# A change to a kernel

A Trainium2 kernel in raw Bass. Each change is traced through the code before it is run; then its result is given, and at the end why.

## The inputs

From the reference program:

~~~python
D_MODEL = 1024
BATCH = 1
SEQ = 256
DEPTH = 1
DEC_BATCH = 8
DEC_SEQ = 1
PAST_LEN = 2048
PAGE_SIZE = 128
D_MIX = D_MODEL
CONV_CH = D_MIX // 2
CONV_WIDTH = 31
GDN_HEADS = 4
GDN_DK = 128
GDN_DV = 128
GDN_QK = GDN_HEADS * GDN_DK
GDN_V = GDN_HEADS * GDN_DV
QKV_CH = 2 * GDN_QK + GDN_V
SHORT_CONV = 4
GDN_CHUNK = 64
N_MEM = 256
X_HEADS = 4
X_HEAD_DIM = D_MODEL // X_HEADS
N_EXPERTS = 32
TOP_K = 4
D_EXPERT = D_MODEL
SWIGLU_LIMIT = 7.0
SWIGLU_ALPHA = 1.702
NORM_EPS = 1e-6
OFF_QKV = 2 * CONV_CH
OFF_Z = OFF_QKV + QKV_CH
OFF_A = OFF_Z + GDN_V
OFF_B = OFF_A + GDN_HEADS
P_IN = OFF_B + GDN_HEADS
kernel_name = 'hymba_conformer_gdn_moe_step'
~~~

The reference program's inputs, by name, type and shape:

~~~text
x_prompt: float32 [1, 256, 1024]
mem_prompt: float32 [1, 256, 1024]
x_sample: float32 [8, 1, 1024]
state_conformer_conv: float32 [1, 8, 30, 512]
state_gdn_conv: float32 [1, 8, 3, 1536]
state_gdn: float32 [1, 8, 4, 128, 128]
cache_mem_k: float32 [1, 8, 256, 4, 256]
cache_mem_v: float32 [1, 8, 256, 4, 256]
w_in: float32 [1, 1024, 3080]
b_glu: float32 [1, 1024]
w_dw: float32 [1, 31, 512]
b_dw: float32 [1, 512]
ln_g: float32 [1, 512]
ln_b: float32 [1, 512]
w_sc: float32 [1, 4, 1536]
a_log: float32 [1, 4]
dt_bias: float32 [1, 4]
g_onorm: float32 [1, 128]
w_out: float32 [1, 1024, 1024]
g_mix: float32 [1, 1024]
g_xattn: float32 [1, 1024]
g_mem: float32 [1, 1024]
w_xq: float32 [1, 1024, 1024]
w_mk: float32 [1, 1024, 1024]
w_mv: float32 [1, 1024, 1024]
w_xo: float32 [1, 1024, 1024]
g_moe: float32 [1, 1024]
w_router: float32 [1, 1024, 32]
b_router: float32 [1, 32]
w_gu: float32 [1, 32, 1024, 2048]
b_gu: float32 [1, 32, 2048]
w_dn: float32 [1, 32, 1024, 1024]
b_dn: float32 [1, 32, 1024]
g_final: float32 [1024]
~~~

## The kernel

This version passes the check below. Parts that the changes do not touch are left out, as marked.

~~~python
import math
from contextlib import ExitStack
import concourse.bass as bass
from concourse import mybir
ALU = mybir.AluOpType
ACT = mybir.ActivationFunctionType
AX = mybir.AxisListType
F32 = mybir.dt.float32
I32 = mybir.dt.int32
U32 = mybir.dt.uint32
P = 128
def pre_moe_jobs(levels, sample_groups):
# ... lines 13 to 47 left out
    jobs += [("s_attn", 1), ("attn", 6), ("attn", 7), ("s_attn_t",)]
    jobs += [("xo", d) for d in range(8)]
    jobs += [("logits",), ("moe_norm",), ("logits_t",), ("h_tok", 0), ("h_tok", 1)] + [("h_tok", i) for i in range(2, 6)]
    jobs += [("position",)]
    return jobs
def bass_hymba_step(nc, a, outs):
# ... lines 54 to 57 left out
    TP = x_prompt.shape[1]
    TS = x_sample.shape[0]
    T = TP + TS
    D = x_prompt.shape[2]
    KT = D // P
    NT = TP // P
    H = st_gdn.shape[2]
    BH = TS * H
    E = w_gu.shape[1]
# ... lines 67 to 76 left out
    SLOTS = 64
    RANKED = SLOTS - x_sample.shape[0]
# ... lines 79 to 82 left out
    NG = BH // GROUP
    ROWS = [(0, 0, P), (1, P, P), (2, TP, TS)]
    with ExitStack() as ctx:
        def sb(name, shape, dt=F32):
            t = ctx.enter_context(nc.sbuf_tensor(name, shape, dt))
            return t[tuple(slice(None) for _ in shape)]
        sems = {}
        def sem(name):
            if name not in sems:
                sems[name] = ctx.enter_context(nc.semaphore(name))
            return sems[name]
# ... lines 94 to 112 left out
        def wait_filled(eng, *key):
            eng.wait_ge(sem(f"filled{job(key) % 8}"), uses(key))
        def wait_drained(eng, *key):
            eng.wait_ge(sem(f"drained{job(key) % 8}"), uses(key))
        ring = sb("ring", [P, 12, 2048])
        region_m = sb("region_m", [P, 8192])
        region_p = sb("region_p", [P, 10560])
        scratch = ring[:, 8:12, :].rearrange("p s n -> p (s n)")
        def carve(base, at, n, dims=None, **sizes):
            v = base[:, at:at + n]
            return v.rearrange(dims, **sizes) if dims else v
        ident = sb("ident", [P, P])
        tri = sb("tri", [P, P])
# ... lines 126 to 144 stand in the diff
        x_tok = carve(region_m, 0, 3 * D, "p (t d) -> p t d", t=3)
        x_sq = carve(region_m, 3 * D, 3 * D, "p (t d) -> p t d", t=3)
        u_raw = carve(region_p, 0, QF * (HS + T), "p (f t) -> p f t", f=QF)
        qkv = carve(region_p, 3204, QF * T, "p (f t) -> p f t", f=QF)
        rows = carve(region_p, 3204, 2 * P, "p (a n) -> p a n", a=2)
        glu = carve(region_p, 6372, CF * (HC + T), "p (f t) -> p f t", f=CF)
        conv = carve(region_p, 7548, CF * T, "p (f t) -> p f t", f=CF)
        zg = carve(region_p, 8604, H * T, "p (f t) -> p f t", f=H)
        masks = carve(region_p, 9660, LEVELS * P, "p (l n) -> p l n", l=LEVELS)
        short_rows = scratch[0:TS * HS, 0:QF * P]
        short_hist = carve(scratch, 1536, QF * TS * HS, "p (f b j) -> p f b j", f=QF, b=TS)
        mix_sq = mix
# ... lines 157 to 164 left out
        s_state = [carve(base, 0, BH * P // 2, "p (c n) -> p c n", c=BH // 2) for base in (region_p, scratch)]
# ... lines 166 to 169 left out
        memT = carve(region_m, 0, KT * NMEM, "p (c t) -> p c t", c=KT)
        mkT = carve(region_m, 2048, KT * NMEM, "p (c t) -> p c t", c=KT)
        mem_tok = carve(region_p, 3204, 2 * D, "p (t d) -> p t d", t=2)
        mk_tok = carve(region_m, 4096, 2 * D, "p (t d) -> p t d", t=2)
        mv_tok = carve(region_m, 6144, 2 * D, "p (t d) -> p t d", t=2)
        qT = carve(region_p, 0, KT * T, "p (c t) -> p c t", c=KT)
        oT = carve(region_p, 2112, KT * T, "p (c t) -> p c t", c=KT)
        probs = carve(region_p, 4224, 2048, "p (t h m) -> p t h m", t=NT, h=XH)
        pT = carve(region_p, 6272, 2048, "p (h u t) -> p h u t", h=XH, u=2)
        q_bc = carve(region_p, 6272, 4096, "p (s n) -> p s n", s=4)
# ... lines 180 to 186 stand in the diff
        qk_s = rn[:, 1, P:P + 64].rearrange("p (m f j) -> p m f j", m=2, f=2 * H)
        v_s = rn[:, 1, P + 64:P + 64 + BH]
        s_prod = [carve(region_p, 2112 + 512 * m, 512) for m in range(2)]
        v_blocks = carve(region_p, 5252, 8 * P, "p (r n) -> p r n", r=8)
        s_pr = mix[0:BH, 0, 0:NMEM]
        q_s = mix[0:TS, 2:6, :].rearrange("p a b -> p (a b)")[:, 0:D]
        s_attn_rows = mix[:, 2:4, :].rearrange("p a b -> p (a b)")[:, 0:512]
        s_pT = mix[:, 6:8, :].rearrange("p a b -> p (a b)")[:, 0:2 * TS * BH].rearrange("p (m b c) -> p m b c", m=2, b=TS)
        x2_sq = carve(region_p, 2112, KT * T)
        x3_sq = carve(region_p, 0, KT * T)
        g_bc = mix.rearrange("p a b -> p (a b)")[:, 0:D]
        final = [banks[:, 1024:2048], banks[:, 3072:4096]]
        final_s = banks[:, 0:256]
        g_s = mix.rearrange("p a b -> p (a b)")[:, D:D + 256]
        xs_pad = rn.rearrange("p a b -> p (a b)")[:, 0:256].rearrange("p (d b) -> p d b", d=KT)
        ys = sig.rearrange("p a b -> p (a b)")[:, 0:256]
        sq_s = sig.rearrange("p a b -> p (a b)")[:, 256:512]
        sq_p = hT.rearrange("p a b -> p (a b)")
        h_tok = carve(region_p, 0, 3 * D, "p (t d) -> p t d", t=3)
        y_out = carve(region_p, 0, 3 * D, "p (t d) -> p t d", t=3)
# ... lines 207 to 216 left out
        sel = carve(region_p, 4000, 3 * SLOTS, "p (t s) -> p t s", t=3)
        gsel = carve(region_p, 4192, 3 * P, "p (t s) -> p t s", t=3)
        scat = carve(region_p, 4576, T)
        one_hot = carve(region_p, 4840, SLOTS)
# ... lines 221 to 227 left out
        act_t = carve(region_p, 8488, 512, "p (c m) -> p c m", c=4)
        bias_sb = carve(region_p, 9000, D)
        n_quads_i = sb("n_quads_i", [P, 1], I32)
        last_quad_i = sb("last_quad_i", [P, 1], I32)
        last_item_i = sb("last_item_i", [P, 1], I32)
        q_scratch = nc.dram_tensor("q_scratch", (TS, D), F32, kind="Internal").ap()
        PR = {}
        at = 0
        for name, n in (("mix", 8), ("xattn", 8), ("mem", 8), ("moe", 8), ("b_glu", 8),
# ... lines 237 to 241 left out
        def pcol(name, i):
            return par[:, 0, PR[name] + i:PR[name] + i + 1]
        def dw(tap, f):
            return par[:, 1, tap * CF + f:tap * CF + f + 1]
# ... lines 246 to 283 left out
        LAST = [("qkv", 3), ("qkv", 7), ("qkv", 11), ("z", 3), ("glu_b", 3), ("glu_a", 3), ("mk", 1), ("mk", 3),
                ("mv", 1), ("w_out", 3), ("w_out", 7), ("xq", 3), ("xq", 7), ("mv", 3), ("xo", 3), ("xo", 7)]
        def wslot(g):
            return ring[:, 2 * (g % 4):2 * (g % 4) + 2, :].rearrange("p s n -> p (s n)").rearrange(
                "p (k n) -> p k n", k=KT)
        block = ctx.enter_context(nc.Block())
        PIECES = 6
        NSLOT = 8
        UNROLL = 4
        def piece_src(e, s):
# ... lines 294 to 313 stand in the diff
        def _(sp):
            sp.dma_start(x_tok[:, 0, :], x_prompt[0, 0:P, :]).then_inc(sem("x0_in"), 16)
            sp.dma_start(x_tok[0:TS, 2, :], x_sample[:, 0, :]).then_inc(sem("xs_in"), 16)
            for k, s in ((0, "group0a"), (4, "group0")):
                sp.dma_start(wslot(0)[:, k:k + 4, :], w_in[0, k * P:(k + 4) * P, GROUPS[0][2]:GROUPS[0][2] + 512].rearrange(
                    "(k p) n -> p k n", p=P)).then_inc(sem(s), 16)
            sp.dma_start(wab[:, :, 0:2 * H], w_in[0, :, 3072:3080].rearrange("(k p) n -> p k n", p=P)).then_inc(
                sem("wab_in"), 16)
            sp.dma_start(short_rows, st_short[0].rearrange("b j c -> (b j) c")).then_inc(sem("short_in"), 16)
            sp.dma_start(dtb, dt_bias[0:1, :].to_broadcast([P, H])).then_inc(sem("ab_par"), 16)
            sp.dma_start(alog, a_log[0:1, :].to_broadcast([P, H])).then_inc(sem("ab_par"), 16)
            def load_kv(i):
# ... lines 326 to 339 left out
                src = (cache_k if i < TS else cache_v)[0, i % TS].rearrange("(t p) h d -> p t (h d)", p=P)
                sp.dma_start(kv[i % NKV], src).then_inc(sem(f"kv{i % NKV}"), 16)
            def param(row0, n, src):
                sp.dma_start(rows[row0:row0 + n, 0, :], src).then_inc(sem("param_in"), 16)
            for g, (_, w, c0) in enumerate(GROUPS):
# ... lines 345 to 360 left out
                    sp.dma_start(s_state[0], half[0]).then_inc(sem("s_state_in"), 16)
                    for c in range(NT):
                        wait_drained(sp, "qk", c)
                    sp.dma_start(s_state[1], half[1]).then_inc(sem("s_state_in"), 16)
                    wait_drained(sp, "k_tok", 1)
                    sp.dma_start(mem_tok, mem_prompt[0].rearrange("(t p) d -> p t d", p=P)).then_inc(sem("mem_in"), 16)
                if g >= 4:
                    wait_filled(sp, *LAST[g - 4])
                if g:
# ... lines 370 to 376 stand in the diff
                    wait_filled(sp, "s_attn", 1)
                elif n == 6:
                    for d in range(8):
# ... lines 380 to 405 stand in the diff
                sp.dma_start(g_s[32 * j:32 * (j + 1), :], src).then_inc(sem("g_bc_in"), 16)
            for t, r0, m in ROWS[0:NT]:
                sp.wait_ge(sem("y_rows_out"), t + 1)
                sp.dma_start(y_prompt[0, r0:r0 + P, :], y_out[:, t, :]).then_inc(sem("y_stored"), 16)
            sp.wait_ge(sem("ys_out"), 1)
            store_sample(sp, 3)
            sp.wait_ge(sem("y_stored"), 16 * (NT + 4))
        @block.gpsimd
        def _(pool):
# ... lines 415 to 424 left out
            pool.iota(iota[:, :], [[0, 2], [1, SLOTS]], 1, 0, allow_small_or_imprecise_dtypes=True).then_inc(
                sem("const0"), 1)
            pool.wait_ge(sem("const0"), 1)
            pool.memset(iota[:, :].rearrange("p (u s) -> p u s", u=2)[:, :, RANKED:SLOTS], -1e6)
# ... lines 429 to 454 left out
            pool.iota(iota_s, [[0, 2], [1, SLOTS]], 1, 0, allow_small_or_imprecise_dtypes=True).then_inc(
# ... lines 456 to 482 left out
            for b in range(TS):
                if b >= 4:
                    pool.wait_ge(sem("k_used"), b - 3)
                pool.dma_start(q_bc[:, b % 4, :], q_scratch[b:b + 1, :].to_broadcast([P, D])).then_inc(
# ... lines 487 to 493 left out
            pool.dma_start(bias_sb[0:E, :], b_gu[0, :, 0:D]).then_inc(sem("biases_in"), 16)
            pool.dma_start(bias_sb[E:2 * E, :], b_gu[0, :, D:2 * D]).then_inc(sem("biases_in"), 16)
# ... lines 496 to 498 left out
        def _(pe):
            def project(key, g, f, src, width, ready=None):
# ... lines 501 to 506 left out
                for k in range(KT):
# ... lines 508 to 511 left out
                    m = pe.matmul(ps(key)[:, 0:width], w[:, k, f * P:(f + 1) * P], src[:, k, 0:width],
                                  start=(k == 0), stop=(k == KT - 1))
# ... lines 514 to 528 left out
            def narrow(key, w, ready):
                open_bank(pe, key)
                for k in range(KT):
                    ready(k)
                    j = k % 4
                    m = pe.matmul(ps(key)[j * E:(j + 1) * E, 0:T], w[:, k, :], hT[:, k, :], start=(k < 4),
                                  stop=(k >= 4))
                filled(m, key)
            def fold_rows(key, src, n):
                open_bank(pe, key)
                wait_drained(pe, src)
                pe.wait_ge(sem("fold"), 1)
                for t, r0, m in ROWS:
                    ins = pe.matmul(ps(key)[0:m, n * t:n * t + n], folded[:, r0:r0 + m], fold[:, 0:n], start=True,
                                    stop=True)
                filled(ins, key)
            BUSY = {("x_t", 0): (4, 4), ("x_t", 2): (1, 1), ("x_t", 4): (1, 1), ("x_t", 6): (1, 1), ("x_root",): (3, 1),
                    ("qkv", 0): (4, 1), ("s_attn_t",): (1, 4), ("xo", 0): (3, 4)}
# ... lines 547 to 551 left out
            for key in sorted(JOB, key=JOB.get):
# ... lines 553 to 597 left out
                elif kind == "qkv":
                    project(key, key[1] // 4, key[1] % 4, hT, T, lambda k: pe.wait_ge(sem("h_mix"), k + 1))
                elif kind == "z":
                    project(key, 3, key[1], hT, T)
                elif kind == "glu_b":
                    project(key, 4, key[1], hT, T)
                elif kind == "glu_a":
                    project(key, 5, key[1], hT, T)
# ... lines 606 to 614 left out
                elif kind in ("decay_row", "beta_row"):
                    c = key[1]
                    src = (inv_x if kind == "decay_row" else inv_t)[c]
                    open_bank(pe, key)
                    pe.wait_ge(sem(kind), c + 1)
                    filled(pe.matmul(ps(key)[:, :], ones[:, :], src.rearrange("p h n -> p (h n)"), start=True,
# ... lines 621 to 716 left out
                elif kind == "s_decay":
                    open_bank(pe, key)
                    pe.wait_ge(sem("s_rhs"), 1)
                    filled(pe.matmul(ps(key)[:, 0:2 * BH], ones[0:TS, :], s_rhs[0:TS, :], start=True, stop=True), key)
                elif kind == "s_kq":
                    open_bank(pe, key)
                    pe.wait_ge(sem("s_kq"), 1)
                    filled(pe.matmul(ps(key)[:, 0:BH], ones[:, :], s_kq[:, :], start=True, stop=True), key)
                elif kind in ("s_krow", "s_vrow"):
                    open_bank(pe, key)
                    pe.wait_ge(sem("k_pad" if kind == "s_krow" else "v_pad"), 1)
                    src = k_pad if kind == "s_krow" else v_pad
                    filled(pe.transpose(ps(key)[:, 0:P], src.rearrange("p j r -> p (j r)"), ident[:, :]), key)
# ... lines 730 to 740 left out
                elif kind == "s_rd":
                    open_bank(pe, key)
                    pe.wait_ge(sem("pick"), 1)
                    rd = ps(key)[:, 0:2 * BH].rearrange("p (b h k) -> p b h k", b=TS, h=H)
# ... lines 745 to 766 left out
                elif kind in ("mk", "mv"):
# ... lines 768 to 771 left out
                    for k in range(KT):
                        wait_drained(pe, "mem_t", k)
                        ins = pe.matmul(ps(key)[:, :], memT[:, k, t * P:(t + 1) * P], wslot(g)[:, k, :],
                                        start=(k == 0), stop=(k == KT - 1))
# ... lines 776 to 786 left out
                elif kind == "o_norm":
# ... lines 788 to 790 left out
                    filled(pe.matmul(ps(key)[:, 0:T], ones[:, :], mix[:, h, :], start=True, stop=True), key)
# ... lines 792 to 822 left out
                elif kind == "w_out":
# ... lines 824 to 826 left out
                    project(key, 9 + key[1] // 4, key[1] % 4, mix, T)
                elif kind == "x_norm":
                    token_sums(key, x2_sq, "x2_sum", 4)
                elif kind == "xq":
                    project(key, 11 + key[1] // 4, key[1] % 4, hT, T)
                elif kind == "q_s":
# ... lines 833 to 835 left out
                    for k in range(KT):
                        pe.wait_ge(sem("h_xattn"), k + 1)
                        for h in range(XH):
                            c0 = (h % 2) * XD
                            ins = pe.matmul(ps(key)[32 * h:32 * h + TS, 0:XD], hT[:, k, TP:T],
                                            wslot(11 + h // 2)[:, k, c0:c0 + XD], start=(k == 0), stop=(k == KT - 1))
# ... lines 842 to 875 left out
                elif kind == "s_score_t":
                    open_bank(pe, key)
                    pe.wait_ge(sem("k_used"), TS)
                    for m in range(2):
                        ins = pe.transpose(ps(key)[0:BH, m * P:(m + 1) * P], s_sc[:, m, :], ident[:, :])
                    filled(ins, key)
                elif kind == "s_prob_t":
                    open_bank(pe, key)
                    pe.wait_ge(sem("s_probs"), 1)
                    for m in range(2):
                        ins = pe.transpose(ps(key)[:, m * BH:(m + 1) * BH], s_pr[:, m * P:(m + 1) * P],
                                           ident[0:BH, 0:BH])
                    filled(ins, key)
                elif kind == "s_attn":
                    open_bank(pe, key)
                    wait_drained(pe, "s_prob_t")
                    for b in range(4 * key[1], 4 * key[1] + 4):
                        i = TS + b
                        pe.wait_ge(sem(f"kv{i % NKV}"), 16 * (i // NKV + 1))
                        for m in range(2):
                            for n in range(2):
                                j = 2 * m + n
                                ins = pe.matmul(ps(key)[j * BH:(j + 1) * BH, :], s_pT[:, m, b, :],
# ... lines 899 to 903 left out
                elif kind == "s_attn_t":
# ... lines 905 to 910 left out
                elif kind == "xo":
                    if key[1] == 0:
                        for d in range(8):
                            wait_drained(pe, "attn", d)
                        wait_drained(pe, "s_attn_t")
# ... lines 916 to 918 left out
                elif kind == "logits":
                    pe.wait_ge(sem("wr_in"), 32)
                    narrow(key, wr, lambda k: pe.wait_ge(sem("h_moe"), k + 1))
                elif kind == "logits_t":
                    fold_rows(key, "logits", E)
                elif kind == "h_tok":
# ... lines 925 to 927 left out
                    for u in range(4):
                        ins = pe.transpose(ps(key)[0:m, u * P:(u + 1) * P], hT[:, 4 * hf + u, r0:r0 + m], ident[:, :])
# ... lines 930 to 943 left out
            def halves(n, lhs, rhs0, rhs1, start, stop):
                for u, rhs in ((0, rhs0), (1, rhs1)):
                    ins = pe.matmul(bank[n][u * SLOTS:(u + 1) * SLOTS, :], lhs, rhs, start=start, stop=stop)
                return ins
            def gather(i, last):
                pe.wait_ge(sem("sel_ready"), i + 1)
                pe.wait_ge(sem("hg_rows_ready"), i + 1)
                for t, r0, m in ROWS[0:last + 1]:
                    ins = halves(2, sel[0:m, t, :], h_tok[0:m, t, 0:512], h_tok[0:m, t, 512:1024], t == 0, t == last)
# ... lines 953 to 966 left out
            def add_bias(n, r, start):
                for u in range(2):
                    pe.matmul(bank[n][u * SLOTS:(u + 1) * SLOTS, :], one_hot[r * E:(r + 1) * E, :],
                                    bias_sb[r * E:(r + 1) * E, u * 512:(u + 1) * 512], start=start, stop=False)
            def scatter(i, part):
# ... lines 972 to 974 left out
                for n in range(4 * part, 4 * part + 4):
# ... lines 976 to 980 left out
                        pe.wait_ge(sem("scat_added"), 8 * i + (n - 2))
                    pe.matmul(bank[SCATTER_BANKS[n % 4]][:, 0:T], y_rows[u * SLOTS:(u + 1) * SLOTS, c * P:(c + 1) * P],
                              scat[u * SLOTS:(u + 1) * SLOTS, :], start=True, stop=True).then_inc(
                        sem("scattered"), 1)
            gather(0, 2)
            stay_busy(bank[4], 3, 1)
            turn_gathered(0)
            stay_busy(bank[4], 3, 1)
            pe.wait_ge(sem("biases_in"), 16 * 3)
            def place_free(i):
# ... lines 991 to 1003 stand in the diff
                ins.then_inc(sem("piece_used"), 1)
            def biases(i):
                pe.wait_ge(sem("one_hot"), i + 1)
                pe.wait_ge(sem("y_ready"), i + 1)
                add_bias(5, 2, True)
                add_bias(0, 0, False)
                add_bias(1, 1, False)
# ... lines 1011 to 1023 stand in the diff
                i = UNROLL * q + u
                place_free(i)
                for s in range(3):
                    weights(q, u, first, s)
                turn_gates(i)
                biases(i)
                weights(q, u, first, 3)
                gather(i + 1, 1)
                scatter(i, 0)
                turn_gathered(i + 1)
                pe.wait_ge(sem("act_ready"), i + 1)
# ... lines 1035 to 1045 stand in the diff
                item(last_quad, u, False)
            u = UNROLL - 1
            last = last_quad * UNROLL + u
            def residual_rows(t, hf):
                _, r0, m = ROWS[t]
                for k in range(4):
                    pe.matmul(final[t][:, hf * 512 + k * P:hf * 512 + (k + 1) * P], xT[:, 4 * hf + k, r0:r0 + P],
                              ident[:, :], start=(k == 0), stop=False)
            def residual_sample():
                pe.wait_ge(sem("xs_pad"), 1)
                for d in range(KT):
                    j, c = divmod(d, 2)
                    pe.matmul(final_s[32 * j:32 * (j + 1), c * P:(c + 1) * P], xs_pad[:, d, :], ident[:, :],
                              start=(c == 0), stop=False)
            def scatter_rows(t, stop, c0=0, c1=512):
                _, r0, m = ROWS[t]
                for hf in range(2):
                    ins = pe.matmul(final[t][:, hf * 512 + c0:hf * 512 + c1],
                                    scat[hf * SLOTS:(hf + 1) * SLOTS, r0:r0 + P],
                                    y_rows[hf * SLOTS:(hf + 1) * SLOTS, c0:c1], start=False, stop=stop)
                if stop:
                    ins.then_inc(sem("final_rows"), 1)
            def scatter_sample(stop):
                for j in range(4):
                    hf, c = divmod(j, 2)
                    ins = pe.matmul(final_s[32 * j:32 * j + TS, :], scat[hf * SLOTS:(hf + 1) * SLOTS, TP:T],
                                    y_rows[hf * SLOTS:(hf + 1) * SLOTS, c * 256:(c + 1) * 256], start=False, stop=stop)
# ... lines 1073 to 1075 left out
            weights(last_quad, u, False, 0)
            weights(last_quad, u, False, 1)
            for hf in range(2):
                residual_rows(0, hf)
            weights(last_quad, u, False, 2)
            turn_gates(last, 4)
            biases(last)
            weights(last_quad, u, False, 3)
# ... lines 1084 to 1094 left out
            second_weights(last_quad, u, False, (4,))
            turn_gates(last + 1, 4)
            second_weights(last_quad, u, False, (5,))
# ... lines 1098 to 1110 left out
        def _(act):
            def load(dst, src, s):
                act.dma_start(dst, src).then_inc(sem(s), 16)
            load(x_tok[:, 1, :], x_prompt[0, P:2 * P, :], "x1_in")
            load(rows[PR["mix"]:PR["mix"] + 8, 0, :], g_mix[0].rearrange("(c p) -> c p", p=P), "gmix_in")
# ... lines 1116 to 1122 left out
            def inv_root(key, width, scale):
                wait_filled(act, *key)
                link(act.activation(rn[:, 1, 0:width], ps(key)[:, 0:width], ACT.Ln, bias=eps_t[:, 0:1], scale=scale))
                drained(act.activation(rn[:, 0, 0:width], rn[:, 1, 0:width], ACT.Exp, scale=-0.5), key)
                wait_drained(act, *key)
            def gain_and_square(kind, d, gain, sq, h_sem, sq_sem):
                wait_drained(act, kind, d)
                act.mul(hT[:, d, :], xT[:, d, :], pcol(gain, d)).then_inc(sem(h_sem), 1)
                act.activation(sq[:, d * T:(d + 1) * T], xT[:, d, :], ACT.Square).then_inc(sem(sq_sem), 1)
            def token_roots(key, n, dst, s, bias):
                wait_filled(act, *key)
                link(act.activation(dst[0:n, :], ps(key)[0:n, 0:6:2], ACT.Ln, bias=eps_t[0:n, 0:1], scale=1.0 / D))
# ... lines 1135 to 1142 left out
            link(act.activation(x_rs, x_ss, ACT.Ln, bias=eps_t[:, 0:1], scale=1.0 / D))
# ... lines 1144 to 1149 left out
            load(wr, w_router[0].rearrange("(k p) n -> p k n", p=P), "wr_in")
            load(br_bc, b_router[0:1, :].to_broadcast([P, E]), "wr_in")
# ... lines 1152 to 1212 left out
            def glu_gate(i):
# ... lines 1214 to 1216 left out
                drained(act.activation(sig[:, i % 2, :], ps(("glu_b", i))[:, 0:T], ACT.Sigmoid,
                                       bias=pcol("b_glu", CF + i)), ("glu_b", i))
            order = sorted(JOB, key=JOB.get)
            for key in order[JOB[("inv_t", 0, 0)]:JOB[("mk", 0)]]:
# ... lines 1221 to 1234 left out
                elif key[0] == "s_decay":
                    ln_exp_table()
                    wait_filled(act, "s_decay")
                    act.activation(s_eg, ps(("s_decay",))[:, 0:BH], ACT.Exp)
                    drained(act.copy(s_beta, ps(("s_decay",))[:, BH:2 * BH]), ("s_decay",))
# ... lines 1240 to 1258 left out
            link(act.activation(m_rs, m_ss, ACT.Ln, bias=eps_t[:, 0:1], scale=1.0 / D))
# ... lines 1260 to 1266 left out
            for h in range(H):
                wait_drained(act, "o_t", 1)
                act.activation(mix[:, h, :], mix[:, H + h, :], ACT.Square).then_inc(sem("o_sq"), 1)
            for h in range(H):
                wait_filled(act, "o_norm", h)
                drained(act.activation(mix[:, h, :], ps(("o_norm", h))[:, 0:T], ACT.Ln, bias=eps_t[:, 0:1],
# ... lines 1273 to 1275 left out
            act.activation(mix[:, 0:H, :], mix[:, 0:H, :], ACT.Exp, scale=-0.5).then_inc(sem("o_inv_root"), 1)
# ... lines 1277 to 1292 left out
            for f in range(CF):
                act.activation(mix[:, f, :], conv[:, f, :], ACT.Silu, scale=pcol("ln_g", f),
# ... lines 1295 to 1321 left out
            act.activation(s_pr, ps(("s_score_t",))[0:BH, 0:NMEM], ACT.Exp, bias=smx[0:BH, 0:1],
                           accum_out=smx[0:BH, 1:2]).then_inc(sem("s_exp"), 1)
# ... lines 1324 to 1335 left out
            drained(act.copy(folded, ps(("logits",))[:, 0:T]), ("logits",))
            wait_filled(act, "moe_norm")
            link(act.activation(x3_rs[:, 0:2], ps(("moe_norm",))[:, 0:4:2], ACT.Ln, bias=eps_t[:, 0:1], scale=1.0 / D))
            link(act.activation(x3_rs[0:TS, 2:3], ps(("moe_norm",))[0:TS, 4:5], ACT.Ln, bias=eps_t[0:TS, 0:1],
                                scale=1.0 / D))
# ... lines 1341 to 1361 left out
            def gathered_columns(i, n):
                act.wait_ge(sem("hg_t"), i + 1)
                act.copy(hg.rearrange("p c (u s) -> p (c u) s", u=2)[:, :, 0:n],
                         bank[3][:, :].rearrange("p (c s) -> p c s", s=SLOTS)[:, :, 0:n]).then_inc(sem("hg_ready"), 1)
            act.preload_act_table(ACT.Sigmoid)
            gathered_rows(0)
            gathered_columns(0, SLOTS)
# ... lines 1369 to 1373 left out
            def act_columns(i, n):
                act.wait_ge(sem("act_turned"), i + 1)
                act.copy(act_t.rearrange("p c m -> p (c m)"), bank[n][:, :]).then_inc(sem("act_t_ready"), 1)
            with act.Fori(0, last) as i:
# ... lines 1378 to 1382 left out
                act.wait_ge(sem("piece_used"), PIECES * i + PIECES)
# ... lines 1384 to 1389 left out
            act.wait_ge(sem("piece_used"), PIECES * last + PIECES)
# ... lines 1391 to 1393 left out
            def final_root(src, t):
                link(act.activation(f_rs[:, t:t + 1], src, ACT.Ln, bias=eps_t[:, 0:1], scale=1.0 / D))
                act.activation(f_rs[:, t:t + 1], f_rs[:, t:t + 1], ACT.Exp, scale=-0.5).then_inc(sem("f_rs"), 1)
            for t in range(NT):
                act.wait_ge(sem("final_rows"), 1 + 2 * t)
                link(act.activation(sq_p[:, t * D:(t + 1) * D], final[t], ACT.Square, accum_out=f_ss[:, t:t + 1]))
                final_root(f_ss[:, t:t + 1], t)
                if t == 0:
                    act.wait_ge(sem("final_rows"), 2)
                    act.activation(sq_s, final_s, ACT.Square, accum_out=f_ss[:, 2:3]).then_inc(sem("sq_s"), 1)
            act.wait_ge(sem("fold_s"), 1)
            final_root(bank[4][:, 0:1], 2)
            act.wait_ge(sem("xs_pad"), 2)
            act.wait_ge(sem("f_rs"), 3)
            act.mul(ys, ys, f_rs[:, 2:3]).then_inc(sem("ys_out"), 1)
            act.wait_ge(sem("ys_out"), 1)
            for j in range(3):
                store_sample(act, j)
        @block.vector
        def _(dve):
            chain = [0]
            def link(ins):
                chain[0] += 1
                ins.then_inc(sem("dve_step"), 1)
                dve.wait_ge(sem("dve_step"), chain[0])
            def add_squares(sq, k, s):
                dve.wait_ge(sem(f"{s}_sq"), k + 1)
                ins = dve.tensor_tensor(sq[:, 0:T], sq[:, 0:T], sq[:, k * T:(k + 1) * T], ALU.add)
                if k < KT - 1:
# ... lines 1423 to 1435 left out
            dve.memset(rn[:, 0, 0:2 * P], 0.0).then_inc(sem("pad_zero"), 1)
            wait_filled(dve, "gmix")
            drained(dve.tensor_copy(par[:, 0, 0:8], ps(("gmix",))[:, 0:8]), ("gmix",))
# ... lines 1439 to 1442 left out
            def param(i):
                n0, n = (8, PAR_ROWS) if i == 0 else (0, DW_ROWS)
                wait_filled(dve, "param", i)
                drained(dve.tensor_copy(par[:, i, n0:n], ps(("param", i))[:, n0:n]), ("param", i))
            wait_filled(dve, "x_root")
            for c in range(8):
                wait_drained(dve, "x_t", c)
                ins = dve.scalar_tensor_tensor(out=hT[:, c, :], in0=xT[:, c, :], scalar=pcol("mix", c),
# ... lines 1451 to 1463 left out
            def decay_inputs():
                wait_filled(dve, "ab")
                drained(dve.tensor_copy(folded, ps(("ab",))[:, 0:T]), ("ab",))
# ... lines 1467 to 1473 left out
            def conv_short(f):
                wait_drained(dve, "qkv", f)
                for j in range(SC):
                    w = pcol("w_sc", j * QF + f)
                    src = u_raw[:, f, j:j + TP]
                    if j == 0:
                        link(dve.tensor_scalar(qkv[:, f, 0:TP], src, w, None, ALU.mult))
# ... lines 1481 to 1487 left out
                    if j:
                        ins = dve.scalar_tensor_tensor(out=qkv[:, f, 0:TP], in0=src, scalar=w, in1=qkv[:, f, 0:TP],
# ... lines 1490 to 1517 left out
            for j, v in enumerate((g_log, beta)):
                ins = dve.tensor_tensor(s_rhs[0:TS, j * BH:(j + 1) * BH].rearrange("p (b h) -> p b h", b=TS),
# ... lines 1520 to 1571 left out
            def conv_some(n):
                for f, j in conv_steps[:n]:
                    dve.wait_ge(sem("dve_step"), conv_mark[f])
                    src = glu[:, f, j:j + TP]
                    sample = conv[:, f, TP:T]
                    if j == 0:
                        wait_drained(dve, "glu_a", f)
                        ins = dve.tensor_scalar(conv[:, f, 0:TP], src, dw(0, f), pcol("b_dw", f), ALU.mult, ALU.add)
                    elif j < TAPS:
                        ins = dve.scalar_tensor_tensor(out=conv[:, f, 0:TP], in0=src, scalar=dw(j, f),
                                                       in1=conv[:, f, 0:TP], op0=ALU.mult, op1=ALU.add)
                    elif j == TAPS:
                        wait_drained(dve, "conv_hist", f // 2)
                        w = par[:, 1, 0:DW_ROWS].rearrange("p (j f) -> p f j", f=CF)[:, f, 0:HC]
# ... lines 1586 to 1601 left out
            for key in order[JOB[("inv_t", 0, 0)]:JOB[("w_neg",)]]:
# ... lines 1603 to 1643 left out
                elif key[0] == "s_kq":
                    wait_filled(dve, "s_kq")
                    drained(dve.tensor_copy(s_kq[:, :], ps(("s_kq",))[:, 0:BH]), ("s_kq",))
                elif key[0] == "glu_a":
# ... lines 1648 to 1650 left out
                    drained(dve.scalar_tensor_tensor(out=glu[:, i, HC:HC + T], in0=ps(key)[:, 0:T],
                                                     scalar=pcol("b_glu", i), in1=sig[:, i % 2, :], op0=ALU.add,
# ... lines 1653 to 1656 left out
            rd = ps(("s_rd",))[:, 0:2 * BH].rearrange("p (c j) -> p c j", j=2)
# ... lines 1658 to 1667 left out
            drained(dve.tensor_tensor(mix[:, H:2 * H, TP:T], s_o.rearrange("p (b h) -> p h b", b=TS),
                                      s_kq.rearrange("p (b h) -> p h b", b=TS), ALU.add), ("s_rd",))
            conv_some(5)
            def o_rows(c):
                wait_filled(dve, "o_t", c)
                drained(dve.tensor_copy(mix[:, H:2 * H, c * P:(c + 1) * P], by_head(("o_t", c))), ("o_t", c))
# ... lines 1674 to 1701 left out
            dve.scalar_tensor_tensor(out=mix[:, H:2 * H, :], in0=mix[:, H:2 * H, :], scalar=pcol("onorm", 0),
                                     in1=mix[:, 0:H, :], op0=ALU.mult, op1=ALU.mult).then_inc(sem("o_scaled"), 1)
# ... lines 1704 to 1710 left out
            dve.tensor_tensor(conv, conv, rn[:, 0, :].unsqueeze(1).to_broadcast([P, CF, T]), ALU.mult).then_inc(
                sem("ln_scaled"), 1)
            dve.wait_ge(sem("z_silu"), 1)
            dve.tensor_tensor(mix[:, H:2 * H, :], mix[:, H:2 * H, :], zg, ALU.mult).then_inc(sem("mix_gdn"), 1)
# ... lines 1715 to 1723 left out
            for b in range(TS):
                dve.wait_ge(sem(f"kv{b % NKV}"), 16 * (b // NKV + 1))
                dve.wait_ge(sem(f"q_bc{b % 4}"), 16 * (b // 4 + 1))
                for m in range(2):
                    for h in range(XH):
                        kb = kv[b % NKV][:, m, h * XD:(h + 1) * XD]
                        ins = dve.tensor_tensor_reduce(kb, kb, q_bc[:, b % 4, h * XD:(h + 1) * XD], 1.0, 0.0,
                                                       ALU.mult, ALU.add, s_sc[:, m, b * XH + h:b * XH + h + 1])
# ... lines 1732 to 1750 left out
            link(dve.tensor_reduce(smx[0:BH, 0:1], ps(("s_score_t",))[0:BH, 0:NMEM], AX.X, ALU.max))
            dve.tensor_scalar(smx[0:BH, 0:1], smx[0:BH, 0:1], -1.0, None, ALU.mult).then_inc(
                sem("s_neg_max"), 1)
            dve.wait_ge(sem("s_exp"), 1)
            drained(dve.reciprocal(smx[0:BH, 2:3], smx[0:BH, 1:2]), ("s_score_t",))
            wait_drained(dve, "s_score_t")
            dve.tensor_scalar(s_pr, s_pr, smx[0:BH, 2:3], None, ALU.mult).then_inc(sem("s_probs"), 1)
            wait_filled(dve, "s_prob_t")
            dve.wait_ge(sem("s_pT_zero"), 1)
            for m in range(2):
                for b in range(TS):
                    c = m * BH + b * XH
# ... lines 1763 to 1774 left out
            wait_filled(dve, "s_attn_t")
            v = ps(("s_attn_t",))[:, :].rearrange("p (e u m q b h) -> p e u m q b h", e=2, u=2, m=2, q=2, b=TS)
            for q in range(2):
                for e in range(2):
                    h = 2 * q + e
                    ins = dve.tensor_reduce(oT[:, 2 * h:2 * h + 2, TP:T], v[:, e, :, :, q, :, h].rearrange(
                        "p u m b -> p u b m"), AX.X, ALU.add)
            drained(ins, ("s_attn_t",))
            dve.memset(y_rows, 0.0).then_inc(sem("y_ready"), 1)
            dve.memset(hg_rows, 0.0).then_inc(sem("hg_rows_ready"), 1)
# ... lines 1785 to 1791 stand in the diff
                    add_squares(x3_sq, d - 1, "x3")
            add_squares(x3_sq, 7, "x3")
            dve.memset(lg, 0.0)
            link(dve.memset(sel[:, 2, :], 0.0))
            link(dve.tensor_copy(sel[0:TS, 2, RANKED:SLOTS], ident[0:TS, 0:TS]))
            link(dve.memset(key8, -1e38))
            link(dve.memset(lg[:, :, E:E + 4], -1e38))
            wait_filled(dve, "logits_t")
            wait_drained(dve, "moe_norm")
            for t, _, m in ROWS:
                ins = dve.scalar_tensor_tensor(out=lg[0:m, t, 0:E], in0=ps(("logits_t",))[0:m, t * E:(t + 1) * E],
                                               scalar=x3_rs[0:m, t:t + 1], in1=br_bc[0:m, :], op0=ALU.mult,
                                               op1=ALU.add)
            drained(ins, ("logits_t",))
            wait_drained(dve, "logits_t")
# ... lines 1807 to 1831 left out
            def select(e, i):
                for t in range(2):
                    ins = dve.tensor_scalar(sel[:, t, :], iota[:, 0:SLOTS], posm[:, t, bass.ds(e, 1)], None,
# ... lines 1835 to 1846 left out
                        sem("scat_added"), 1)
            def expert_column(e):
                dve.tensor_copy(one_hot, fold[:, bass.ds(e, 1)].to_broadcast([P, SLOTS])).then_inc(sem("one_hot"), 1)
# ... lines 1850 to 1858 left out
            dve.tensor_scalar(n_quads_i[:, :], cmax[:, 4:5], float(E // UNROLL), None, ALU.mult).then_inc(
                sem("routed"), 1)
            for dst, n in ((last_quad_i, E // UNROLL), (last_item_i, E)):
                dve.tensor_scalar(dst[:, :], cmax[:, 4:5], float(n), -1.0, ALU.mult, ALU.add).then_inc(
                    sem("routed"), 1)
            def activate(i):
                dve.wait_ge(sem("piece_used"), PIECES * i + 4)
# ... lines 1866 to 1877 left out
            with dve.Fori(0, last) as i:
                prev = (i + (E - 1)) % E
                nxt = (i + 1) % E
                select_gates(prev, i)
                dve.wait_ge(sem("gsel_ready"), i + 1)
                dve.tensor_scalar(posm[:, :, bass.ds(prev, 1)], posm[:, :, bass.ds(prev, 1)], -float(RANKED), None,
                                  ALU.add).then_inc(sem("pos_moved"), 1)
                dve.wait_ge(sem("pos_moved"), i + 1)
                dve.wait_ge(sem("gathered"), i + 1)
                select(nxt, i + 1)
# ... lines 1888 to 1893 stand in the diff
            activate(last)
            select_gates(E - 1, last + 1)
            dve.wait_ge(sem("g_bc_in"), 80)
            for t in range(NT):
                dve.wait_ge(sem("f_rs"), t + 1)
                dve.scalar_tensor_tensor(out=y_out[:, t, :], in0=final[t], scalar=f_rs[:, t:t + 1], in1=g_bc,
                                         op0=ALU.mult, op1=ALU.mult).then_inc(sem("y_rows_out"), 1)
                if t == 0:
                    dve.wait_ge(sem("sq_s"), 1)
                    dve.tensor_tensor(ys, final_s, g_s, ALU.mult).then_inc(sem("xs_pad"), 1)
_INS = ["x_prompt", "mem_prompt", "x_sample", "state_conformer_conv", "state_gdn_conv", "state_gdn", "cache_mem_k",
        "cache_mem_v", "w_in", "b_glu", "w_dw", "b_dw", "ln_g", "ln_b", "w_sc", "a_log", "dt_bias", "g_onorm",
        "w_out", "g_mix", "g_xattn", "g_mem", "w_xq", "w_mk", "w_mv", "w_xo", "g_moe", "w_router", "b_router",
        "w_gu", "b_gu", "w_dn", "b_dn", "g_final"]
_OUTS = [(1, 256, 1024), (8, 1, 1024), (1, 1, 30, 512), (1, 1, 3, 1536), (1, 1, 4, 128, 128), (1, 1, 256, 4, 256),
         (1, 1, 256, 4, 256), (1, 8, 30, 512), (1, 8, 3, 1536), (1, 8, 4, 128, 128)]
def kernel(**inputs):
    import numpy as _np
# ... lines 1912 to 1918 stand in the diff
        arrays[f"in_{name}"] = v
        args.append(nc.dram_tensor(f"in_{name}", v.shape, _mybir.dt.from_np(v.dtype), kind="ExternalInput").ap())
    outs = [nc.dram_tensor(f"out_{i}", s, _mybir.dt.float32, kind="ExternalOutput").ap()
            for i, s in enumerate(_OUTS)]
    bass_hymba_step(nc, args, outs)
    r = _run(nc, [arrays], core_ids=[0])
    return tuple(r.results[0][f"out_{i}"] for i in range(len(_OUTS)))
~~~

## The check

Each version is built for the chip and then run in the instruction-level simulator with its race detector on. The run must end, and the outputs must be finite and agree with the reference within bounds. A version can fail by a data race, a semaphore race, a deadlock, NaN or inf, wrong values, a read of memory that it has not written, or a refusal by the build. The simulator fills memory that was never written with NaN and refuses most reads of bytes that still belong to an earlier tile.

## Change 1, to the kernel above

~~~diff
--- before.py
+++ after.py
@@ -126,19 +126,20 @@
         tri_strict = sb("tri_strict", [P, P])
         ones = sb("ones", [P, P])
         iota = sb("iota", [P, 2 * SLOTS])
-        par = sb("par", [P, 2, P])
+        late = sb("late", [P, 4096])
+        par = carve(late, 0, 2 * P, "p (a n) -> p a n", a=2)
         xT = sb("xT", [P, KT, T])
         hT = sb("hT", [P, KT, T])
         mix = sb("mix", [P, KT, T])
-        rn = sb("rn", [P, 2, T])
-        folded = sb("folded", [P, T])
+        rn = carve(late, 256, 2 * T, "p (a t) -> p a t", a=2)
+        folded = carve(late, 784, T)
         fold = sb("fold", [P, E])
-        sig = sb("sig", [P, 2, T])
+        sig = carve(late, 1048, 2 * T, "p (a t) -> p a t", a=2)
         wab = sb("wab", [P, KT, E])
         iota_s = wab.rearrange("p k n -> p (k n)")[:, 0:2 * SLOTS]
         own_slot = wab.rearrange("p k n -> p (k n)")[:, 2 * SLOTS:2 * SLOTS + E]
-        wr = sb("wr", [P, KT, E])
-        br_bc = sb("br_bc", [P, E])
+        wr = carve(late, 1576, KT * E, "p (k n) -> p k n", k=KT)
+        br_bc = carve(late, 1832, E)
         small = sb("small", [P, 512])
         eps_t = sb("eps_t", [P, 4])
         inv_len = carve(region_m, 0, 2 * H * T, "p (f t) -> p f t", f=2 * H)
@@ -180,7 +181,7 @@
         kv = [v.rearrange("p (t d) -> p t d", t=2)
               for v in [ring[:, 8 + i, :] for i in range(4)] + [region_m[:, 4096:6144]]]
         NKV = len(kv)
-        s_sc = sb("s_sc", [P, 2, BH])
+        s_sc = carve(late, 1864, 2 * BH, "p (m n) -> p m n", m=2)
         k_pad = rn[:, 0, 0:P].rearrange("p (j r) -> p j r", j=4)
         v_pad = rn[:, 0, P:2 * P].rearrange("p (j r) -> p j r", j=4)
         k_row = rn[:, 1, 0:P]
@@ -294,20 +295,26 @@
             if s < 4:
                 return w_gu[0, e, 2 * s * P:2 * (s + 1) * P, :].rearrange("(p v) n -> p (v n)", v=2)
             return w_dn[0, e, 4 * (s - 4) * P:4 * (s - 3) * P, :].rearrange("(p v) n -> p (v n)", v=4)
-        EXTRA = NSLOT
-        extra = [v.rearrange("p a b -> p (a b)")[:, 0:2 * D] for v in (hT, mix)]
-        def slot_of(n, first):
-            return n if first and n <= EXTRA else (n - 1) % NSLOT
+        WIDE = 4 * (NSLOT + 2)
+        FIRST_QUADS = 2
+        extra = [[v.rearrange("p a b -> p (a b)")[:, 0:2 * D] for v in (hT, mix)],
+                 [late[:, 0:2 * D], late[:, 2 * D:4 * D]]]
+        def slot_of(n):
+            return n % (NSLOT + 2) if n < WIDE else (n - WIDE) % NSLOT
+        def loads(n):
+            return n // (NSLOT + 2) + 1 if n < WIDE else WIDE // (NSLOT + 2) + (n - WIDE) // NSLOT + 1
         def piece_slot(j):
             if j < 6:
                 return ring[:, 2 * j:2 * j + 2, :].rearrange("p s n -> p (s n)")
             return region_m[:, 4096 * (j - 6):4096 * (j - 5)]
-        def gu_rows(j, v):
-            return extra[v] if j == EXTRA else piece_slot(j)[:, 2 * v * D:2 * (v + 1) * D]
+        def piece_cols(j, a, b):
+            if j < NSLOT:
+                return piece_slot(j)[:, a:b]
+            return extra[j - NSLOT][a // (2 * D)][:, a % (2 * D):a % (2 * D) + b - a]
         def landed(q, n):
-            return 48 * q + 16 * ((n - 1) // NSLOT + 1)
+            return 48 * q + 16 * (n // NSLOT)
         def landed_first(n):
-            return 32 if n == EXTRA else 16 if n < EXTRA else 16 * ((n - 1) // NSLOT + 1)
+            return (32 if slot_of(n) >= NSLOT else 16) * loads(n)
         def store_sample(eng, j):
             eng.dma_start(y_sample[:, 0, 256 * j:256 * (j + 1)], ys[32 * j:32 * j + TS, :]).then_inc(sem("y_stored"), 16)
         @block.sync
@@ -370,7 +377,19 @@
                     sp.dma_start(wslot(g), cols(w, c0)).then_inc(sem(f"group{g % 4}"), 16)
             for i in range(NKV, 2 * TS):
                 load_kv(i)
-            for n in (0, 1, 4, 5, 6, 7, 2, 3):
+            def fetch(n):
+                j = slot_of(n)
+                src = piece_src(n // PIECES, n % PIECES)
+                if j < NSLOT:
+                    sp.dma_start(piece_slot(j), src).then_inc(sem(f"piece{j}"), 16)
+                else:
+                    for h in range(2):
+                        fetch_half(n, h)
+            def fetch_half(n, h):
+                j = slot_of(n)
+                src = piece_src(n // PIECES, n % PIECES)
+                sp.dma_start(extra[j - NSLOT][h], src[:, 2 * h * D:2 * (h + 1) * D]).then_inc(sem(f"piece{j}"), 16)
+            for n in (0, 1, 4, 5, 6, 7):
                 if n < 4:
                     wait_filled(sp, *LAST[12 + n])
                 elif n == 4:
@@ -380,26 +399,29 @@
                         wait_filled(sp, "attn", d)
                     sp.wait_ge(sem("mk_out"), 16)
                     sp.wait_ge(sem("mv_out"), 16)
-                sp.dma_start(piece_slot(n), piece_src(n // PIECES, n % PIECES)).then_inc(sem(f"piece{n}"), 16)
+                fetch(n)
+            wait_filled(sp, "s_attn_t")
+            fetch_half(8, 1)
+            for n in (2, 3):
+                wait_filled(sp, *LAST[12 + n])
+                fetch(n)
+            wait_drained(sp, "logits_t")
+            fetch(9)
             for i in range(6):
                 wait_filled(sp, "h_tok", i)
-            wait_filled(sp, "s_attn_t")
-            src = piece_src(EXTRA // PIECES, EXTRA % PIECES)
-            for v in range(2):
-                sp.dma_start(extra[v], src[:, 2 * v * D:2 * (v + 1) * D]).then_inc(sem(f"piece{EXTRA}"), 16)
-            for n in range(EXTRA + 1, PIECES * UNROLL):
-                j = slot_of(n, True)
-                sp.wait_ge(sem("piece_used"), n - NSLOT if n <= 2 * NSLOT else n - NSLOT + 1)
-                sp.dma_start(piece_slot(j), piece_src(n // PIECES, n % PIECES)).then_inc(sem(f"piece{j}"), 16)
+            fetch_half(8, 0)
+            for n in range(NSLOT + 2, FIRST_QUADS * PIECES * UNROLL):
+                sp.wait_ge(sem("piece_used"), n - NSLOT - 1)
+                fetch(n)
             sp.wait_ge(sem("routed"), 3)
             nq = sp.value_load(n_quads_i[0:1, 0:1], min_val=E // UNROLL, max_val=5 * E // UNROLL)
-            with sp.Fori(1, nq) as q:
+            with sp.Fori(FIRST_QUADS, nq) as q:
                 e0 = (q * UNROLL) % E
                 for n in range(PIECES * UNROLL):
-                    j = slot_of(n, False)
                     sp.wait_ge(sem("piece_used"), PIECES * UNROLL * q + (n - NSLOT + 1))
-                    sp.dma_start(piece_slot(j), piece_src(e0 + n // PIECES, n % PIECES)).then_inc(sem(f"piece{j}"), 16)
-            sp.wait_ge(sem("piece_used"), EXTRA + 1)
+                    sp.dma_start(piece_slot(n % NSLOT), piece_src(e0 + n // PIECES, n % PIECES)).then_inc(
+                        sem(f"piece{n % NSLOT}"), 16)
+            sp.wait_ge(sem("piece_used"), WIDE)
             sp.dma_start(g_bc, g_final.rearrange("(o n) -> o n", o=1).to_broadcast([P, D])).then_inc(sem("g_bc_in"), 16)
             for j in range(4):
                 src = g_final[256 * j:256 * (j + 1)].rearrange("(o n) -> o n", o=1).to_broadcast([32, 256])
@@ -991,13 +1013,21 @@
                 pe.wait_ge(sem("gu_read"), i + 1)
                 pe.wait_ge(sem("scat_added"), 8 * i + 1)
                 pe.wait_ge(sem("hg_ready"), i + 2)
+            def wait_piece(q, u, first, s):
+                n = PIECES * u + s
+                if first:
+                    n += PIECES * UNROLL * q
+                    j = slot_of(n)
+                    pe.wait_ge(sem(f"piece{j}"), landed_first(n))
+                else:
+                    j = n % NSLOT
+                    pe.wait_ge(sem(f"piece{j}"), landed(q, n))
+                return j
             def weights(q, u, first, s):
-                n = PIECES * u + s
-                j = slot_of(n, first)
-                pe.wait_ge(sem(f"piece{j}"), landed_first(n) if first else landed(q, n))
+                j = wait_piece(q, u, first, s)
                 for v in range(2):
                     x_k = hg[:, 2 * (s % 2) + v, (s // 2) * SLOTS:(s // 2 + 1) * SLOTS]
-                    w = gu_rows(j, v)
+                    w = piece_cols(j, 2 * v * D, 2 * (v + 1) * D)
                     for g in range(2):
                         ins = halves(g, x_k, w[:, g * D:g * D + 512], w[:, g * D + 512:(g + 1) * D],
                                      s == 0 and v == 0, s == 3 and v == 1)
@@ -1011,13 +1041,10 @@
             def second_weights(q, u, first, pieces=(4, 5)):
                 pe.wait_ge(sem("act_t_ready"), UNROLL * q + u + 1)
                 for s in pieces:
-                    n = PIECES * u + s
-                    j = slot_of(n, first)
-                    pe.wait_ge(sem(f"piece{j}"), landed_first(n) if first else landed(q, n))
-                    w = piece_slot(j)
+                    j = wait_piece(q, u, first, s)
                     for v in range(4):
-                        ins = halves(5, act_t[:, v, (s - 4) * SLOTS:(s - 3) * SLOTS],
-                                     w[:, v * D:v * D + 512], w[:, v * D + 512:(v + 1) * D],
+                        w = piece_cols(j, v * D, (v + 1) * D)
+                        ins = halves(5, act_t[:, v, (s - 4) * SLOTS:(s - 3) * SLOTS], w[:, 0:512], w[:, 512:D],
                                      False, s == 5 and v == 3)
                     ins.then_inc(sem("piece_used"), 1)
             def item(q, u, first):
@@ -1035,11 +1062,12 @@
                 turn(act_rows, 4, "act_turned")
                 scatter(i, 1)
                 second_weights(q, u, first)
-            for u in range(UNROLL):
-                item(0, u, True)
+            for q in range(FIRST_QUADS):
+                for u in range(UNROLL):
+                    item(q, u, True)
             pe.wait_ge(sem("routed"), 3)
             last_quad = pe.value_load(last_quad_i[0:1, 0:1], min_val=E // UNROLL - 1, max_val=5 * E // UNROLL - 1)
-            with pe.Fori(1, last_quad) as q:
+            with pe.Fori(FIRST_QUADS, last_quad) as q:
                 for u in range(UNROLL):
                     item(q, u, False)
             for u in range(UNROLL - 1):
@@ -1785,7 +1813,6 @@
             dve.memset(hg, 0.0).then_inc(sem("hg_ready"), 1)
             dve.memset(xl, 0.0).then_inc(sem("gu_read"), 1)
             dve.memset(act_t, 0.0).then_inc(sem("scat_added"), 1)
-            dve.memset(xs_pad, 0.0)
             for d in range(8):
                 add_to_x("xo", d)
                 if d >= 2:
@@ -1888,6 +1915,7 @@
                 activate(i)
                 expert_column(nxt)
                 add_rows(i)
+            dve.memset(xs_pad, 0.0)
             dve.wait_ge(sem("scat_added"), 8 * last + 1)
             dve.tensor_copy(xs_pad[:, :, 0:TS], xT[:, :, TP:T]).then_inc(sem("xs_pad"), 1)
             select_gates(E - 2, last)
@@ -1912,7 +1940,7 @@
     import concourse.bacc as _bacc
     from concourse import mybir as _mybir
     from concourse.bass_utils import run_bass_kernel_spmd as _run
-    nc = _bacc.Bacc("TRN2", target_bir_lowering=False, num_devices=1)
+    nc = _bacc.Bacc("TRN2", target_bir_lowering=False, num_devices=1, dynamic_dma_scratch_size=8192)
     arrays, args = {}, []
     for name in _INS:
         v = _np.ascontiguousarray(inputs[name])
~~~

### Trace

1. The hunks in order.
 - `late` [P,4096]: holds `par` 0–255, `rn` 256–783, `folded` 784–1047, `sig` 1048–1575, `wr` 1576–1831, `br_bc` 1832–1863; their own tensors go.
 - `s_sc` moves to late 1864–1927.
 - Slot maps: ten slots for the first 40 pieces, `FIRST_QUADS = 2`; new `extra`, `piece_cols`, `landed`, `landed_first`.
 - SP: `fetch`, `fetch_half`, the waits before pieces 8, 2, 3 reordered and a new one before piece 9; fetches to piece 47; `Fori(FIRST_QUADS, nq)`; g_bc wait becomes `WIDE`.
 - PE: `wait_piece`, `weights`, `second_weights`; two static quads.
 - DVE: `dve.memset(xs_pad, 0.0)` moves from before the xo jobs to after the expert loop.
 - Builder: `dynamic_dma_scratch_size=8192`.

2. Space. The old tensors held 256+528+264+528+256+32+64 = 1928 columns, so `late` adds 2168 × 4 = 8672 bytes. Printed tensors: ring 98304, region_m 32768, region_p 42240, late 16384, xT/hT/mix 25344, ident/tri/tri_strict/ones 2048, iota 512, fold 128, wab 1024, small 2048, eps_t 16, three integers 12: 220828 bytes. With 8192 of scratch this is 229020 against 224 KiB = 229376, leaving 356 before padding. If the old scratch was the 16 KiB that the Trainium skill's SBUF page names, net growth is 480 bytes. Left-out lines may hold further tensors, so the fit is tight but no printed line breaks it.

3. Slots and semaphores. `slot_of` for n = 0..39 is n%10; n = 40..47 go to slots 0..7. Slot 0 loads are 0, 10, 20, 30, 40: five, ending at 80. In the loop, `landed(2, 0)` = 96 + 0 = 96, the sixth load; `landed(2, 8)` = 112; `landed(2, 23)` = 128; `landed(3, 0)` = 144, the ninth. Slots 8 and 9 take two DMAs per piece and `landed_first` gives 32, 64, 96, 128 for loads 1..4, so every wait is for the full count of both halves. Counts agree.

4. Reuse of slots. For n = 10..39 the wait is `piece_used >= n - 9`: n = 10 needs piece 0 used, count 1; n = 18 needs piece 8, count 9; n = 39 needs piece 29, count 30. For n = 40 the occupant of slot 0 is piece 30, count 31 = 40 - 9; for n = 47 it is piece 37, count 38. In the loop, q = 2, n = 0: 48 - 7 = 41, and the occupant is piece 40. n = 7: 48, occupant 47. All exact, and no two loads of a slot are in flight together.

5. Could SP and PE wait for ever? PE uses pieces 0, 1, 2, 3, 4, 5 per item in ascending order, and SP fetches 10 onward in ascending order needing only older pieces. The early order is 0, 1, 4–7, half of 8, 2, 3, 9, other half of 8; its waits are on jobs that precede the experts. `routed` is produced by DVE before its expert loop. `n_quads` is at least 8, so `Fori(2, nq)` and PE's `Fori(2, last_quad)` plus the last quad cover the same items. No cycle shows.

6. Addressing. `piece_cols(8, 2048, 4096)` gives half 1, columns 0..2047; `piece_cols(9, 3072, 4096)` gives half 1, 1024..2047. `fetch_half` writes src columns 2hD..2(h+1)D to half h. Piece 28 (s = 4) on slot 8 takes four 1024-column rows from halves 0, 0, 1, 1. The mapping is right, and the new operands remain SBUF matmul inputs starting at partition 0.

7. Does a fetch overwrite live data? Half 1 of piece 8 goes to `mix` after `s_attn_t` is filled. The last printed mix users by then are `s_attn_rows`, read by that transpose, and `s_pT`, `s_pr`, `q_s`, whose jobs come earlier. Half 0 goes to `hT` after all six `h_tok` fills. Piece 9 covers all of `late` after `wait_drained(sp, "logits_t")`: `drained(ins, ("logits_t",))` is on the last read of `br_bc`; `folded` was read by the logits_t matmuls, `wr` by logits, `par` by gains feeding hT. `s_sc` was transposed before. The routing lines 1807 to 1831 are left out; no printed name there lies in `late`. These close.

8. End users of the shared bytes. `g_bc` and `g_s` in mix are loaded after `piece_used >= 40`; slot 8's last piece is 38 and slot 9's is 39, so both are consumed. `sq_p` in hT and `ys`, `sq_s` in late come after `final_rows`, much later. The old early zero of `xs_pad` (late 256–511) would be overwritten by pieces 9, 19, 29, 39, which explains its move.

9. Is the moved memset ordered after PE's last read of slot 9? In the loop `activate(i)` waits `piece_used >= 6*i + 4`; with last ≥ 31 the final trip has i ≥ 30, hence at least 184 > 40. PE's reads, and the DMAs that PE waited for, are behind it.

10. Neighbours of the moved memset on DVE are:
 `dve.memset(xs_pad, 0.0)`
 `dve.wait_ge(sem("scat_added"), 8 * last + 1)`
 `dve.tensor_copy(xs_pad[:, :, 0:TS], xT[:, :, TP:T]).then_inc(sem("xs_pad"), 1)`
 The copy writes 8 of every 32 columns of the same 256 that the memset writes. What orders the two writes? The memset has no increment. `scat_added` starts at 1 from `dve.memset(act_t, 0.0)`, and each loop trip's `add_rows` brings 8 more, so 8·last + 1 is reached by instructions in front of the memset. With last = 31, the target 249 comes from trips 0..30; the memset adds nothing. The wait therefore can be satisfied while the memset is still in flight.

11. Can engine order replace the missing wait? The Trainium skill's VectorE page says the DRAIN is a start-to-start gap, not a data-visibility fence, with the tail of a just-written tile seen stale by the next op. It measures a read after write; for write after write it states no guarantee. The kernel itself puts a wait between overlapping DVE writes: `link(dve.memset(sel[:, 2, :], 0.0))` before `link(dve.tensor_copy(sel[0:TS, 2, RANKED:SLOTS], ...))`, and `dve.wait_ge(sem("s_pT_zero"), 1)` before the s_pT writes. The unlinked `dve.memset(lg, 0.0)` is followed by several linked ops before lg is written again. In the old place, the xs_pad memset had all those links between it and the copy; the move took them away.

12. Weighing. Slot counts, landing counts and reuse waits agree, and the late overlay closes on the printed lines. Remaining risks are a few hundred bytes of space and unseen routing scratch. The strongest finding is the pair of writes to `xs_pad`, on every schedule, with only an already-covered wait between them. The race detector is expected to report two unordered writes to the same SBUF bytes; in-order write landing would still give right values, so if the detector accepts same-queue order the version passes.

Verdict before the run: it fails with a data race (chance of passing: 32 in 100).

### Result

The version failed with a data race.

~~~text
RaceCondition: Single-core race (core 0)
WRITE(late) without proper synchronization with prior op WRITE(late) which is DVE instruction #1247, but this WRITE is only synchronized with DVE instructions through #1246.
Prior Instruction I-5946 : DVE Memset out=[dt.float32@late_set+256:[[4096, 128], [1, 256]]] mode=Const constant=0 
Current Instruction I-5952 : DVE TensorCopy wait:S[scat_added]>=R[DVE_tmp_5949] out=[dt.float32@late_set+256:[[4096, 128], [32, 8], [1, 8]]] in=[dt.float32@xT_set+256:[[2112, 128], [264, 8], [1, 8]]]  update:S[xs_pad]++1
~~~

## Trying a fix

Step 10 found this fault. Prior DVE instruction #1247 is the `xs_pad` memset over `late` columns 256–511; the current `TensorCopy` writes 8 of every 32 of them, synchronized only through #1246. The repair needs a wait on the memset's own completion.

~~~diff
--- before.py
+++ after.py
@@ -1916,5 +1916,5 @@
                 expert_column(nxt)
                 add_rows(i)
-            dve.memset(xs_pad, 0.0)
+            link(dve.memset(xs_pad, 0.0))
             dve.wait_ge(sem("scat_added"), 8 * last + 1)
             dve.tensor_copy(xs_pad[:, :, 0:TS], xT[:, :, TP:T]).then_inc(sem("xs_pad"), 1)
~~~

`link` increments `dve_step` when the memset completes and waits for that count, so the copy follows the zeroing, and PE's wait on `xs_pad` then covers both writes. The count stays right if no left-out line links inside the DVE loop, which is likely: a count fixed at build would fall behind there. No space is added. The remaining risk is a second race at the end, hidden so far, over `ys`, `g_bc` or `sq_p`. Chance of passing: 87 in 100.

The patched version passed the check.

The run confirms that waiting on the memset's own completion ends the race, and it showed no second one; it was not made on a chip. The patch cures the fault: `link` supplies the missing increment and wait. It gives up only the overlap of the memset with the instructions behind it on DVE. That no left-out line links inside the loop was a guess, marked as likely; the pass agrees with it but does not print those lines.

## Why change 1 failed

The deciding rule comes from the message: for the race detector, same-queue order does not order two overlapping DVE writes. Before the change, the links between the early memset and the copy, which step 11 names, supplied that order.

The Trainium skill's VectorE page says the DRAIN holds the next op's start but is no visibility fence; the stale cases it gives are reads after writes, and the simulator runs here do not settle what a chip does with these two writes.

The trace in hindsight. Steps 10 and 11 decided it, and the run of the patched version bears them out.

Step 11's `s_pT_zero` example rests on an increment not printed, which need not be DVE's. Step 10's 8 per trip rests partly on left-out lines of `add_rows`. Step 7 rests partly on left-out routing lines.

The patched version keeps `late`, the slots and the scratch size, which settles the doubts of steps 2 and 7 for this check.

To carry over. When a memset is moved down next to a same-engine write of overlapping bytes, check that an explicit drain stands between them, or a wait that needs, directly or through a wait on another engine, an increment from the memset or a later compute instruction on that engine. A wait that earlier instructions already satisfy does not order the memset before the next write.
